# A change to a kernel

A Trainium2 kernel in raw Bass. Each change is traced through the code before it is run; then its result is given, and at the end why.

## The inputs

From the reference program:

~~~python
D_MODEL = 2048
BATCH = 1
SEQ = 256
DEPTH = 1
GDN_HEADS = 8
GDN_HEAD_DIM = 128
GDN_WIDTH = GDN_HEADS * GDN_HEAD_DIM
GDN_CONV = 4
GDN_CHUNK = 64
MOBA_HEADS = 8
MOBA_HEAD_DIM = 128
MOBA_WIDTH = MOBA_HEADS * MOBA_HEAD_DIM
MOBA_BLOCK = 256
MOBA_TOPK = 3
MOBA_Q_CHUNK = 16
REL_BUCKETS = 32
REL_MAX_DIST = 2048
D_FF = ((8 * D_MODEL // 3 + 255) // 256) * 256
PROJ_SPLITS = (GDN_WIDTH,) * 4 + (GDN_HEADS,) * 2 + (MOBA_WIDTH,) * 3 + (D_MODEL,) * 2
D_PROJ = sum(PROJ_SPLITS)
RMS_EPS = 1e-6
NEG_INF = -1e30
DEPTH_2 = 2
N_A = DEPTH_2 // 2
N_B = DEPTH_2 - N_A
A_QK_DIM = 128
A_V_DIM = 2 * A_QK_DIM
A_HEADS = D_MODEL // A_V_DIM
A_WIDTH = A_HEADS * A_V_DIM
B_HEAD_DIM = 128
B_HEADS = D_MODEL // B_HEAD_DIM
B_WIDTH = B_HEADS * B_HEAD_DIM
BLOCK = 128
NEG = -1e30
EPS = 1e-5
DN_ALPHA = (2.0 * DEPTH_2) ** 0.25
DN_BETA = (8.0 * DEPTH_2) ** -0.25
_drawn_inputs = setup_inputs
def setup_inputs(seed=0):
    out = dict(first_inputs(seed))
    for name, value in second_inputs(seed + 1).items():
        if name != "x":
            out[name + "_2"] = value
    return out
def setup_inputs(seed=0):
    import zlib
    import numpy as np
    out = dict(_drawn_inputs(seed))
    spreads = {}
    factors = {'q_norm_w': 4.722,
     'k_norm_w': 4.987,
     'b_mod_2': 5.634,
     'a_lam_q2_2': 2.698,
     'a_lam_k2_2': 8.0,
     'a_subln_g_2': 8.0,
     'kv_b_mod_2': 8.0}
    for name, (base, spread) in spreads.items():
        noise = np.random.default_rng([zlib.crc32(name.encode()), seed]).standard_normal(out[name].shape)
        drawn = base * np.exp(spread * noise) if base else spread * noise
        out[name] = __import__('jax').numpy.asarray(drawn.astype(out[name].dtype))
    for name, factor in factors.items():
        out[name] = (out[name] * factor).astype(out[name].dtype)
    return out
~~~

## The kernel

This version passes the check below. Parts that the changes do not touch are left out, as marked.

~~~python
import math
from contextlib import ExitStack
import numpy as np
import concourse.bass as bass
from concourse import mybir
F32 = mybir.dt.float32
F32R = mybir.dt.float32r
ALU = mybir.AluOpType
ACT = mybir.ActivationFunctionType
AX = mybir.AxisListType
ds = bass.ds
P = 128
T = 256
HALVES = T // P
D = 2048
KD = D // P
# ... lines 17 to 23 left out
H3 = 16
# ... lines 25 to 35 left out
IDENT, ONES, CAUSAL, DIST = 0, 128, 256, 384
# ... lines 37 to 73 left out
class Chain:
    def __init__(self, engine, sem):
        self.engine, self.sem, self.n = engine, sem, 0
    def inc(self, ins):
        ins.then_inc(self.sem, 1)
        self.n = self.n + 1
    def wait(self):
        self.engine.wait_ge(self.sem, self.n)
    def link(self, ins):
        self.inc(ins)
        self.wait()
def block_kernel(nc, x, norm_mix_w, w_in, conv_w, a_log, dt_bias, gdn_o_norm_w, q_norm_w, k_norm_w,
# ... lines 86 to 90 left out
    with ctx:
# ... lines 92 to 107 left out
        f_first = place("f_first", [P, H3, P], F32, at[0])
# ... lines 109 to 174 left out
        s_hi = slot("s_hi", 0, [P, KD, T], F32R)
        s_lo = slot("s_lo", 2, [P, KD, T], F32R)
# ... lines 177 to 180 left out
        s2_hi = slot("s2_hi", 6, [P, KD, T], F32R)
        s2_lo = slot("s2_lo", 8, [P, KD, T], F32R)
        q_f = slot("q_f", 0, [P, KD, T])
        gate_f = slot("gate_f", 2, [P, HALVES, D])
        f_rows = slot("f_rows", 12, [P, H3, T])
# ... lines 186 to 190 left out
        zf_sb = slot("zf_sb", 14, [P, 2, T], extra=6144)
# ... lines 192 to 207 left out
        operand_of = {"d": (s_hi, s_lo), "f": (s2_hi, s2_lo)}
        SS, RR, GCOL, BB, EGL, NEGA, ALOG, DTB = 0, 32, 64, 128, 144, 176, 177, 178
        LN_STATS, LN_MOMENTS = 336, 322
        E6, E5, QNS, BFC, MX, SUM, RCP, LAM, RELB, FCOL, CACT = (
            179, 180, 181, 182, 192, 256, 320, 384, 400, 416, 448)
        c_act = small[:, CACT:CACT + KD]
        def sm(col, n=1, p0=0, p1=P):
            return small[p0:p1, col:col + n]
# ... lines 216 to 227 left out
        ident = keep[:, IDENT:IDENT + P]
        ones = keep[:, ONES:ONES + P]
        bank = [ctx.enter_context(nc.psum_tensor(f"bank{b}", [P, COLS], F32)) for b in range(8)]
        acc = (bank[0:2], bank[2:4])
        TURN, SPARE, MODB = 4, 6, 7
# ... lines 233 to 235 left out
        f_scr = nc.dram_tensor("f_scr", (H3, T), F32).ap()
# ... lines 237 to 239 left out
        def vector_rows():
# ... lines 241 to 252 left out
            pairs += [
                (sm(ALOG, 1, 32, 32 + H1), a_log[0].unsqueeze(1)), (sm(DTB, 1, 32, 32 + H1), dt_bias[0].unsqueeze(1)),
                (sm(BFC, 1, 0, H3), kv_b_f_2.unsqueeze(1)),
# ... lines 256 to 270 left out
        act_own, dve_own = sem("act_own"), sem("dve_own")
        S = {}
        def signal(name):
            if name not in S:
                S[name] = sem(name)
            return S[name]
        PLAN = [
# ... lines 278 to 280 left out
            ("v3", 2, 16, 0), ("k3", 2, 16, 0), ("q3", 2, 16, 0), ("g3", 2, 16, 0), ("o3", 2, 16, 0),
        ]
        TURN_AHEAD = {"qkv": 8, "branch": H1 // 2 + H1, "ffn": 8, "v2": 8, "o2": 8, "v3": 8, "k3": 8, "o3": 8}
# ... lines 284 to 288 left out
        CUT_AHEAD = {"qkv": 8, "branch": H1 // 2, "ffn": 8, "v2": 8, "o2": 8, "v3": 8, "k3": 8, "o3": 8}
# ... lines 290 to 314 left out
        PACE = {"d": (3, 1, H2), "f": (3, 2, H3)}
# ... lines 316 to 334 left out
        SCORES_B = SPARE
# ... lines 336 to 338 left out
        def _(sp):
# ... lines 340 to 435 left out
            for name, w, col0 in (
                ("down", w_ffn_down[0], 0), ("v2", a_w_in_2[0], 2 * D), ("k2", a_w_in_2[0], D), ("q2", a_w_in_2[0], 0),
                ("g2", a_w_in_2[0], 3 * D), ("o2", a_w_out_2[0], 0), ("v3", kv_w_2, D), ("k3", kv_w_2, 0),
                ("q3", b_w_in_2[0], 0), ("g3", b_w_in_2[0], D), ("o3", b_w_out_2[0], 0),
# ... lines 440 to 451 left out
        def _(pe):
            def turn(n, src, bank_read=None, banks=(TURN, TURN + 1)):
# ... lines 454 to 458 left out
                for f in range(2):
                    for th in range(HALVES):
                        ins = pe.transpose(b[:, f * T + th * P:f * T + (th + 1) * P], src(f, th), ident)
# ... lines 462 to 554 left out
            def across_body(name, i, hi, lo, between=None, cut_by=None):
                pr = products[name]
                def due(j):
                    if between:
                        between(j)
                for x in range(2):
                    across_chunk(pr, i, x, hi, lo, due, cut_by)
            pe.wait_ge(signal("keep_in"), 16)
            pe.wait_ge(signal("mix_in"), 16)
            pe.transpose(bank[SPARE][:, 3 * P:3 * P + KD], rows[0:KD, 0], ident[0:KD, 0:KD]).then_inc(signal("mix_sum"), 1)
            def turn_first(q):
# ... lines 566 to 569 left out
                for f in range(2):
                    for th in range(HALVES):
                        ins = pe.transpose(b[:, f * T + th * P:f * T + (th + 1) * P],
                                           xn[:, th, (2 * q + f) * P:(2 * q + f + 1) * P], ident)
# ... lines 574 to 576 left out
            def turn_rows():
                pe.wait_ge(signal("vectors_in"), 16 * (len(vector_rows()) - 1))
                for n, r in enumerate(ROWS_USED):
                    ins = pe.transpose(bank[SPARE][:, n * P:n * P + r], rows[0:r, n], ident[0:r, 0:r])
                ins.then_inc(signal("cols_sum"), 1)
            def thin(wh, wl, hi, lo):
                o = bank[SPARE][:, 0:T]
# ... lines 584 to 598 left out
            across_body("qkv", 0, u_hi, u_lo, first_due, {q: q + 1 for q in range(8)})
            pe.wait_ge(signal("cols_set"), 3)
            for i in range(1, products["qkv"].bodies):
                across_body("qkv", i, u_hi, u_lo)
# ... lines 603 to 610 left out
            def delta_net():
# ... lines 612 to 614 left out
                sums, over_roots = bank[SPARE][0:2 * H1, 0:T], gates8[0:2 * H1, 1]
                placed = 0
                for at_ in range(2, NORM_SLOTS):
# ... lines 618 to 624 left out
                    for r in NORMED_AT.get(at_, ()):
# ... lines 626 to 630 left out
                        for f in range(2):
                            b = 2 * r + f
                            ins = pe.matmul(bank[TURN + r % 2][:, f * T:(f + 1) * T],
                                            ident[0:2 * H1, b:b + 1].broadcast_to([2 * H1, P]), over_roots, start=True, stop=True)
                        ins.then_inc(signal("roots_placed"), 1)
                        placed = placed + 1
                    if at_ == 12:
                        pe.wait_ge(signal("rows32_in"), 16)
                        for th in range(HALVES):
                            ins = pe.transpose(bank[SPARE][:, th * 32:(th + 1) * 32], g_rows32[0:32, th * P:(th + 1) * P],
                                               ident[0:32, 0:32])
                        ins.then_inc(signal("cols_sum"), 1)
# ... lines 643 to 647 left out
                pe.matmul(bank[SPARE][0:H1, 0:T], small[0:BUCKETS, RELB:RELB + H1], early[0:BUCKETS, ONEHOT:ONEHOT + T],
# ... lines 649 to 682 left out
            def turn_probs_b(h):
# ... lines 684 to 686 left out
                for c in range(3):
                    ins = pe.transpose(bank[PROBS_T][:, c * P:(c + 1) * P], probs[:, h % 4, c * P:(c + 1) * P], ident)
# ... lines 689 to 699 left out
            def delta_group(hg):
                pe.wait_ge(signal("normed"), 8 if hg else 4)
                for g in range(4):
# ... lines 703 to 705 left out
                    for h in range(HG):
                        b = conv_out[:, (1 + g // 2) * H1 + HG * hg + h, th * P:(th + 1) * P]
                        ins = pe.transpose(bank[4 + g % 2][:, h * P:(h + 1) * P], b, ident)
# ... lines 709 to 873 left out
            def mod_columns(n):
                r0, r1 = ((0, 48), (48, 128))[n]
                pe.wait_ge(signal("mod_rows_in"), 16 * (n + 1))
                pe.transpose(bank[SPARE][:, 0:r1 - r0], mod_rows[0:r1 - r0, :], ident[0:r1 - r0, 0:r1 - r0]).then_inc(
# ... lines 878 to 892 left out
            def turn_probs(p, h, src):
# ... lines 894 to 896 left out
                for c in range(3):
                    ins = pe.transpose(bank[PROBS_T][:, c * P:(c + 1) * P], src[:, c * P:(c + 1) * P], ident)
# ... lines 899 to 903 left out
                b, pt = bank[OUTS], work_t[:, h % 2]
                v = [v_sb[:, th, h * width:(h + 1) * width] for th in range(HALVES)]
                pe.matmul(b[:, 0:width], pt[:, 0:P], v[0], start=True, stop=True)
                pe.matmul(b[:, width:2 * width], pt[:, P:T], v[0], start=True, stop=False)
                pe.matmul(b[:, width:2 * width], pt[:, T:3 * P], v[1], start=False, stop=True).then_inc(
                    signal(p + "_out"), 1)
            def turn_outputs(pr, p, block_of, n, c):
                pe.wait_ge(signal("o_gated"), 4 * n + c + 1)
                scores = PACE[p][2] * (2 if p == "d" else 1)
                turn_all(pr.ahead0 + 2 * c, 2, lambda f, th: block_of(outputs_of[p], 4 * c + f, th),
                         None if c else lambda q: (signal(p + "_biased"), scores), SCORES)
            def gate_product(name, p, width, parts, out_turn):
                pr = products[name]
                for i in range(pr.bodies):
                    def due(j, i=i):
                        slot = i * pr.units + j
                        if slot in OUT_TURNS:
                            out_turn(OUT_TURNS.index(slot))
                        if p == "d" and slot == 1:
                            pe.wait_ge(turn_free, pr.ahead0)
                            rest_of_mods()
                        for h in heads_at(p, slot, 0):
                            for c in range(parts):
                                scores2(p, parts * h + c)
                        for h in heads_at(p, slot, 4):
                            if h == 0:
                                pe.wait_ge(turn_free, pr.ahead0)
                                pe.wait_ge(mod_copied, 3)
                            turn_probs(p, h, work[:, parts * h % 4])
                        for h in heads_at(p, slot, 6):
                            attend2(p, h, width)
                    plain_body(name, i, *operand_of[p], due)
            def second_out(name, p, out_turn, between=None):
                pr = products[name]
                for i in range(pr.bodies):
                    def due(j, i=i):
                        if i == 0 and j == 2:
                            out_turn(3)
                        if between:
                            between(i, j)
                    plain_body(name, i, *operand_of[p], due,
                               {2 * c: pr.ahead0 + 2 * c + 2 for c in range(4)} if i == 0 else None)
            pe.wait_ge(signal("modc_ready"), 1)
            pe.matmul(bank[SPARE][:, 128:130], ones, small[:, LAM:LAM + 2], start=True, stop=True).then_inc(
                signal("lam_sum"), 1)
            plain_body("v2", 0, s_hi, s_lo, lambda j: j == 2 and last_x("down", "v2"), {6: products["v2"].turn0})
            plain_body("v2", 1, s_hi, s_lo)
            for i in range(2):
                across_body("k2", i, s_hi, s_lo)
            for i in range(2):
                across_body("q2", i, s_hi, s_lo)
            pe.wait_ge(signal("lam_exp"), 1)
            pe.wait_ge(mod_copied, 2)
            def wide_heads(o, f, th):
                first = f // 2 * 2 * T + th * T + f % 2 * P
                return o[:, first:first + P]
            def out_turn_d(c):
                turn_outputs(products["o2"], "d", wide_heads, 0, c)
            gate_product("g2", "d", 2 * DH, 2, out_turn_d)
            def columns_due(i, j):
                if i == 0 and j == 6:
                    mod_columns(1)
            second_out("o2", "d", out_turn_d, columns_due)
            pe.wait_ge(signal("d_out_copied"), H2)
            pr = products["v3"]
            def turn_normed(c):
                pe.wait_ge(signal("ln_out"), HALVES * (c + 1))
                turn_x(products["v3"], c, lambda q: (signal("h_odd"), c) if q else (signal("h_block"), 8 + c))
            turn_normed(0)
            turn_normed(1)
            for i in range(2):
                def due(j, i=i):
                    if i == 0 and j < 2:
                        turn_normed(2 + j)
                    if i == 0 and j == 8:
                        pe.wait_ge(signal("ws_split"), 2)
                        thin(ws2_hi, ws2_lo, s_hi, s_lo).then_inc(signal("logits"), 1)
                    for c in range(4):
                        if i * products["v3"].units + j == S2_SLOTS[c]:
                            turn_x(products["k3"], c)
# ... lines 984 to 999 stand in the diff
            second_out("o3", "f", out_turn_f)
        def bc_rows(ap, n):
            return bass.AP(ap.tensor, ap.offset, [[0, P], [T, n], [1, T]])
        def bc_vector(ap):
            return bass.AP(ap.tensor, ap.offset, [[0, P], [1, ap.shape[-1]]])
        @block.scalar
        def _(act):
            own = Chain(act, act_own)
            def split(pr, i, j):
                n0 = pr.unit0 + RING + j
                s = j % RING
                act.wait_ge(w_landed[s], i * (4 * pr.units) + 16 * (n0 // RING + 1))
                act.wait_ge(w_used, i * pr.units + (n0 - RING + 1))
                act.copy(w_hi[:, s], raw[:, s]).then_inc(hi_done, 1)
            def body(name, i, drain, between=None, limit=UNITS, finish=None):
                pr = products[name]
                half = pr.units // 2
                for j in range(pr.units):
                    if between:
                        between(j)
                    if finish and j == pr.units - 2:
                        finish()
                    if not isinstance(i, int) or pr.unit0 + i * pr.units + RING + j < limit:
                        split(pr, i, j)
                    if j % half == half - 1 and not (finish and j == pr.units - 1):
                        act.wait_ge(w_used, i * pr.units + (pr.unit0 + j + 1))
                        drain(pr, i, j // half)
            def nothing(pr, i, x):
                pass
            def mod_rows_of(n0, chunks):
                return mods[n0 * 4:(n0 + chunks) * 4, :].rearrange("r (q c) -> (r q) c", c=SQ)
            def first_mods():
                act.wait_ge(mod_sum, 1)
                act.copy(gemv_row[:].rearrange("p b c -> p (b c)"), bank[MODB][:, 0:2 * SQ]).then_inc(mod_copied, 1)
                last = (MOD_FIRST - 2 * BATCH) * COLS // SQ
                act.copy(gemv_last[0:last], bank[MODB][0:last, 2 * SQ:3 * SQ]).then_inc(mod_copied, 1)
                act.wait_ge(mod_copied, 2)
                for b in range(2):
                    act.dma_start(mod_rows_of(b * BATCH, BATCH), gemv_row[:, b]).then_inc(mod_stored, 16)
                act.dma_start(mod_rows_of(2 * BATCH, MOD_FIRST - 2 * BATCH), gemv_last[0:last]).then_inc(mod_stored, 16)
            def rest_of_mods():
                rows_used = REST * COLS // SQ
                act.wait_ge(mod_sum, 2)
                act.copy(gemv_row[0:rows_used].rearrange("p b c -> p (b c)"), bank[PROBS_T][0:rows_used, 0:2 * SQ]).then_inc(
                    mod_copied, 1)
                act.wait_ge(mod_copied, 3)
                for b in range(2):
                    act.dma_start(mod_rows_of(MOD_FIRST + b * REST, REST), gemv_row[0:rows_used, b]).then_inc(mod_stored, 16)
            def hi_of_turn(n, parity, dst, scale_col=None, banks=(TURN, TURN + 1)):
                act.wait_ge(turned, n + 1)
                b = bank[banks[parity]]
                if scale_col is None:
                    act.copy(dst, b[:].rearrange("p (f t) -> p f t", f=2)).then_inc(turn_hi, 1)
                    return
                for f in range(2):
                    ins = act.activation(dst[:, f], b[:, f * T:(f + 1) * T], ACT.Copy, scale=cols[:, scale_col + f:scale_col + f + 1])
                ins.then_inc(turn_hi, 1)
            def his_of_stage(pr, i, x, dst):
                for q in range(2):
                    hi_of_turn(i * pr.turns + (pr.turn0 + q), q, dst[:, ds(i * 4 + 2 * q, 2)])
            def root(n, src, dst, scale, eps_col, what):
                act.activation(dst, src, ACT.Sqrt, bias=sm(eps_col, 1, 0, src.shape[0]), scale=scale).then_inc(signal(what), 1)
            act.wait_ge(signal("constants_set"), 1)
            own.link(act.activation(sm(RCP + 62), sm(E6), ACT.Sqrt, bias=sm(E6)))
            for th in range(HALVES):
                act.wait_ge(x_in[th], 16)
                own.inc(act.activation(xn[:, th], xs[:, th], ACT.Square, accum_out=sm(SS + th)))
            own.wait()
            root(0, sm(SS, HALVES), sm(RR, HALVES), 1.0 / D, E6, "root_x")
            def first_high(j):
                act.wait_ge(w_landed[j], 16)
                act.copy(w_hi[:, j], raw[:, j]).then_inc(hi_done, 1)
            def operand_high(q):
                hi_of_turn(q, q % 4, u_hi[:, 2 * q:2 * q + 2], MIX_W + 2 * q, FIRST_BANKS)
            first_high(0)
            act.wait_ge(signal("cols_set"), 1)
            for q in range(4):
                operand_high(q)
                if q < 3:
                    first_high(q + 1)
# ... lines 1080 to 1101 left out
            def decay_gates(j):
                if j == 8:
                    act.wait_ge(signal("logits"), 1)
                    own.inc(act.activation(gates8[0:H1, 0], bank[SPARE][0:H1, 0:T], ACT.Sigmoid))
# ... lines 1106 to 1110 left out
                if j == 11:
                    act.wait_ge(signal("g_summed"), 1)
                    own.inc(act.activation(gates8[hd, 3], gates8[hd, 3], ACT.Exp))
# ... lines 1114 to 1141 left out
            def delta_net():
                yield
                for at_ in range(1, NORM_SLOTS):
# ... lines 1145 to 1154 left out
                    if at_ == 7:
                        act.wait_ge(signal("sq_sum"), 8)
                        act.wait_ge(signal("g_summed"), 1)
                        root(0, bank[SPARE][0:2 * H1, 0:T], gates8[0:2 * H1, 1], 1.0, E6, "root_done")
# ... lines 1159 to 1366 left out
            def v3_operand(q):
# ... lines 1368 to 1374 left out
                act.copy(s_hi[:, 2 * q:2 * q + 2], blocks).then_inc(turn_hi, 1)
# ... lines 1376 to 1385 left out
            for i in range(2):
                def between(j, i=i):
# ... lines 1388 to 1393 left out
                    for c in chunks_due(products["down"], i, j - 1):
                        high_of_h(0, 2 * c, s_hi)
                        high_of_h(0, 2 * c + 1, s_hi)
# ... lines 1397 to 1447 left out
            def gate_product(name, p, width, parts, out):
                pr = products[name]
                for i in range(pr.bodies):
                    def between(j, i=i):
# ... lines 1452 to 1462 left out
                        for h in heads_at(p, slot, 7):
                            act.wait_ge(signal(p + "_out"), h + 1)
                            if p == "d":
                                for th in range(HALVES):
                                    own.inc(act.activation(ln_junk[:, th * T:(th + 1) * T], bank[OUTS][:, th * T:(th + 1) * T],
# ... lines 1468 to 1474 left out
            act.activation(sm(LAM, 2), bank[SPARE][:, 128:130], ACT.Exp).then_inc(signal("lam_exp"), 1)
            act.dma_start(subln_bc[:], bc_vector(a_subln_g_2)).then_inc(signal("subln_in"), 16)
            act.dma_start(dist[:], keep_const[:, DIST:DIST + T]).then_inc(signal("dist_in"), 16)
            def last_h(j):
                if j == 4:
                    high_of_h(0, 6, s_hi)
                    high_of_h(0, 7, s_hi)
# ... lines 1482 to 1487 left out
            act.dma_start(ws2_raw[:], kv_w_2[:, 2 * D:2 * D + H3].rearrange("(t p) n -> p t n", p=P)).then_inc(
                signal("ws_in"), 16)
            def forget_weights(i, j):
                if i == 0 and j == 7:
                    act.wait_ge(signal("ws_in"), 32)
                    act.wait_ge(signal("ws_zero"), 2)
                    act.copy(ws2_hi[:, :, 0:H3], ws2_raw[:]).then_inc(signal("ws_high"), 1)
# ... lines 1495 to 1498 left out
            for i in range(2):
                def between(j, i=i):
# ... lines 1501 to 1506 left out
                    for c in range(4):
                        if i * products["v3"].units + j == S2_SLOTS[c] + 2:
                            high_of_h(2, 2 * c, s2_hi)
                            high_of_h(2, 2 * c + 1, s2_hi)
                body("v3", i, value_drain, between)
            act.wait_ge(signal("forget_arg"), 1)
            own.link(act.activation(zf_sb[0:H3, 0], zf_sb[0:H3, 0], ACT.Exp))
            act.activation(zf_sb[0:H3, 0], zf_sb[0:H3, 0], ACT.Ln, bias=1.0).then_inc(signal("forget_log"), 1)
            act.wait_ge(signal("f_ready"), 1)
            act.dma_start(f_scr, zf_sb[0:H3, 0]).then_inc(signal("f_stored"), 16)
            across_product("k3", k_t, 1.0)
            act.wait_ge(signal("f_stored"), 16)
            act.wait_ge(signal("x_weighted"), HALVES)
            act.dma_start(f_rows[:], bc_rows(f_scr, H3)).then_inc(signal("f_in"), 16)
            act.dma_start(f_first[:], bass.AP(f_scr.tensor, f_scr.offset, [[0, P], [T, H3], [1, P]])).then_inc(
                signal("f_in"), 16)
            across_product("q3", q_f, SCALE)
# ... lines 1524 to 1526 left out
        def _(dve):
# ... lines 1528 to 1607 left out
            dve.tensor_copy(cols[:, 0:KD], bank[SPARE][:, 3 * P:3 * P + KD]).then_inc(signal("cols_set"), 1)
# ... lines 1609 to 1623 left out
            def first_due(j):
# ... lines 1625 to 1627 left out
                if j == 5:
                    dve.wait_ge(signal("cols_sum"), 1)
                    for n, r in enumerate(ROWS_USED):
                        first = 0 if n else KD
                        ins = dve.tensor_copy(cols[:, n * P + first:n * P + r], bank[SPARE][:, n * P + first:n * P + r])
                    ins.then_inc(signal("cols_set"), 1)
                    dve.wait_ge(signal("cols_set"), 2)
                if j == 6:
                    dve.wait_ge(signal("keep_in"), 16)
                    dve.tensor_reduce(quads[:], ident.rearrange("p (q c) -> p c q", c=SQ), AX.X, ALU.add).then_inc(
# ... lines 1638 to 1671 left out
            def decay_gates(j):
                if j == 7:
                    logits = bank[SPARE][hd, 0:T]
# ... lines 1675 to 1712 left out
            def delta_net():
                yield from rest(3)
                placed = 0
                for at_ in range(3, NORM_SLOTS):
# ... lines 1717 to 1725 left out
                    if at_ == 13:
                        dve.wait_ge(signal("cols_sum"), 2)
                        dve.tensor_copy(small[:, GCOL:GCOL + 64], bank[SPARE][:, 0:64]).then_inc(signal("cols_set"), 1)
                        dve.wait_ge(signal("cols_set"), 4)
                        for th in range(HALVES):
                            own.inc(dve.tensor_tensor(sm(BB + th * H1, H1), per_token(th, 0), per_token(th, 3), ALU.mult))
# ... lines 1732 to 1738 left out
                def over_root(th):
                    own.inc(dve.tensor_tensor(o_gdn[:, :, th], o_gdn[:, :, th], over_free(sm(RR + th * H1, H1), DH), ALU.mult))
# ... lines 1741 to 1752 left out
                dve.tensor_copy(rel_rows[0:H1, 0:T], bank[SPARE][0:H1, 0:T]).then_inc(signal("rel_ready"), 1)
# ... lines 1754 to 1793 left out
            def maxima(p, a, src):
                c = MX + 2 * a
                own.inc(dve.tensor_reduce(sm(c), src[:, 0:P], AX.X, ALU.max))
# ... lines 1797 to 1811 left out
            def delta_group(hg):
# ... lines 1813 to 1818 left out
                for q in range(2):
                    rr = rows_of_chunk(q)
                    own.inc(dve.tensor_tensor(decay[rr], chunk_columns(g_rows[:], q)[rr], g_col[rr], ALU.subtract))
# ... lines 1822 to 1824 left out
                for g in range(4):
# ... lines 1826 to 1834 left out
                    if g == 3:
                        dve.wait_ge(signal("decay_exp"), hg + 1)
                        own.inc(dve.tensor_tensor(decay[:], decay[:], over_blocks(early[:, INCL:INCL + CHUNK]), ALU.mult))
# ... lines 1838 to 1845 left out
                for q in range(2):
                    rr = rows_of_chunk(q)
                    own.inc(dve.tensor_tensor(l_t[rr], l_t[rr], chunk_columns(beta_rows[:], q)[rr], ALU.mult))
# ... lines 1849 to 1888 left out
                for n in range(1, T // CHUNK):
# ... lines 1890 to 1905 left out
                    elif hg:
# ... lines 1907 to 1909 left out
                        for th in range(HALVES):
                            z = z_sb[:, th].rearrange("p (h c) -> p h c", c=DH)
                            own.inc(dve.tensor_tensor(z, z, over_heads(onorm_bc[:], H1), ALU.mult))
# ... lines 1913 to 1986 left out
            def mod_columns(n):
                r0, r1 = ((0, 48), (48, 128))[n]
                dve.wait_ge(signal("modc_sum"), n + 1)
                if n == 0:
                    own.link(dve.tensor_tensor(modc[:, 0:48], bank[SPARE][:, 0:48], cols[:, B_MOD:B_MOD + 48], ALU.add))
# ... lines 1992 to 1994 left out
                own.inc(dve.tensor_tensor(modc[:, 48:96], bank[SPARE][:, 0:48], cols[:, B_MOD + 48:B_MOD + 96], ALU.add))
                own.link(dve.tensor_tensor(modc[:, 96:128], bank[SPARE][:, 48:80], cols[:, KV_B:KV_B + 32], ALU.add))
# ... lines 1997 to 2010 left out
            def block_low(q):
                dve.wait_ge(turn_hi, products["v3"].cut_ahead0 + q + 1)
                dve.tensor_tensor(s_lo[:, 2 * q:2 * q + 2], h_stage(q), s_hi[:, 2 * q:2 * q + 2].bitcast(F32),
# ... lines 2014 to 2028 left out
            for i in range(2):
                def between(j, i=i):
# ... lines 2031 to 2037 left out
                    for c in chunks_due(pr, i, j - 2):
                        h_low(products["v2"], 2 * c, s_hi, s_lo)
                        h_low(products["v2"], 2 * c + 1, s_hi, s_lo)
# ... lines 2041 to 2051 left out
            def residual_drain(pr, i, x, ths=range(HALVES)):
# ... lines 2053 to 2061 left out
                for th in ths:
                    dve.wait_ge(signal("x_mixed"), 8 * layer + 2 * chunk + th + 1)
                    own.inc(dve.bn_stats(sm(LN_STATS + 24 * th + 6 * chunk, 6), xs[:, th, chunk * COLS:(chunk + 1) * COLS]))
# ... lines 2065 to 2069 left out
            def layer_tail(name, p, layer, extra=None):
# ... lines 2071 to 2089 left out
                def last_of_x():
# ... lines 2091 to 2093 left out
                    if layer:
                        dve.wait_ge(signal("moments"), HALVES + 1)
                        dve.wait_ge(signal("ln_in"), 64)
                        own.inc(centred(0, slice(0, D)))
# ... lines 2098 to 2113 left out
                own.inc(centred(1, parts[0]))
# ... lines 2115 to 2150 left out
            def output_norm(h):
# ... lines 2152 to 2154 left out
                for a in (2 * h, 2 * h + 1):
                    o = outputs_of["d"][:, a * 2 * DH:(a + 1) * 2 * DH]
                    own.inc(dve.scalar_tensor_tensor(out=o, in0=o, scalar=sm(RR + a), in1=subln_bc[:], op0=ALU.mult, op1=ALU.mult))
            def decayed(h):
# ... lines 2159 to 2162 left out
                dve.scalar_tensor_tensor(out=s[:, 0:P], in0=b[:, 0:P], scalar=sm(FCOL + h), in1=f_first[:, h],
                                         op0=ALU.add, op1=ALU.subtract)
                dve.scalar_tensor_tensor(out=s[:, P:3 * P], in0=b[:, P:3 * P], scalar=sm(FCOL + H3 + h), in1=f_rows[:, h],
# ... lines 2166 to 2178 left out
            def gate_product(name, p, width, gate_slots, out):
# ... lines 2180 to 2200 left out
                            if p == "f":
                                dve.wait_ge(signal("f_out_copied"), (c + 1) * COLS // width)
                            gate_outputs(pr, p, c, width)
                    body(name, i, nothing, between)
                if p == "f":
                    dve.wait_ge(signal("f_out_copied"), H3)
                for c in range(len(gate_slots), 2 * pr.bodies):
                    gate_outputs(pr, p, c, width)
            dve.wait_ge(signal("lam_exp"), 1)
            own.link(dve.tensor_tensor(sm(LAM), sm(LAM + 1), sm(LAM), ALU.subtract))
            own.link(dve.tensor_scalar(sm(LAM), sm(LAM), -LAM_INIT, None, ALU.add))
            dve.wait_ge(signal("subln_in"), 16)
            own.link(dve.tensor_scalar(subln_bc[:], subln_bc[:], 1.0 - LAM_INIT, None, ALU.mult))
            dve.wait_ge(signal("dist_in"), 16)
            def last_h(j):
                if j == 3:
                    h_pair(products["v2"], 0, 6)
                    h_pair(products["v2"], 0, 7)
                if j == 4:
                    h_low(products["v2"], 6, s_hi, s_lo)
                    h_low(products["v2"], 7, s_hi, s_lo)
            body("v2", 0, value_drain, last_h)
            body("v2", 1, value_drain)
            plain("k2", across(k_t, 1.0))
            plain("q2", across(q_d, SCALE))
            gate_product("g2", "d", 2 * DH, OUT_GATES, "o2")
            def o2_due(i, j):
                if i == 0 and j == 6:
                    dve.memset(ws2_hi[:].bitcast(F32), 0.0)
                if i == 0 and j == 7:
                    dve.memset(ws2_lo[:].bitcast(F32), 0.0).then_inc(signal("ws_zero"), 1)
                if i == 0 and j == 8:
                    mod_columns(1)
                if i == 0 and j == 9:
                    dve.wait_ge(signal("ws_high"), 2)
                    dve.tensor_tensor(ws2_lo[:, :, 0:H3], ws2_raw[:], ws2_hi[:, :, 0:H3].bitcast(F32), ALU.subtract).then_inc(
                        signal("ws_split"), 1)
            layer_tail("o2", "d", 0, o2_due)
            o2 = products["o2"]
            normalized(0)
            normalized(1)
            even_block(0)
            split(o2, o2.bodies - 1, o2.units - 2)
            block_low(0)
            split(o2, o2.bodies - 1, o2.units - 1)
            for i in range(2):
                def between(j, i=i):
                    if i == 0 and j == 0:
                        even_block(2)
                        block_low(1)
                        normalized(2)
                        block_low(2)
                    if i == 0 and j == 1:
                        normalized(3)
                        even_block(4)
                        block_low(3)
                    if i == 0 and j == 2:
                        block_low(4)
                        even_block(6)
                        block_low(5)
                    if i == 0 and j == 3:
                        block_low(6)
                        block_low(7)
                    slot = i * products["v3"].units + j
                    for c in range(4):
                        for q in (2 * c, 2 * c + 1):
                            if slot == S2_SLOTS[c] + 1:
                                h_pair(products["k3"], 2, q)
                            if slot == S2_SLOTS[c] + 3:
                                h_low(products["k3"], q, s2_hi, s2_lo)
                body("v3", i, value_drain, between)
            dve.wait_ge(signal("logits"), 2)
            z = bank[SPARE][0:H3, 0:T]
            own.inc(dve.tensor_scalar(zf_sb[0:H3, 0], z, sm(BFC, 1, 0, H3), 0.0, ALU.add, ALU.max))
            own.link(dve.tensor_scalar(zf_sb[0:H3, 1], z, sm(BFC, 1, 0, H3), 0.0, ALU.add, ALU.min))
            dve.tensor_tensor(zf_sb[0:H3, 0], zf_sb[0:H3, 1], zf_sb[0:H3, 0], ALU.subtract).then_inc(signal("forget_arg"), 1)
            dve.wait_ge(signal("forget_log"), 1)
            own.link(dve.tensor_tensor(zf_sb[0:H3, 1], zf_sb[0:H3, 1], zf_sb[0:H3, 0], ALU.subtract))
            dve.tensor_tensor_scan(zf_sb[0:H3, 0], keep[0:H3, ONES:ONES + 1].broadcast_to([H3, T]), zf_sb[0:H3, 1], 0.0,
                                   ALU.mult, ALU.add).then_inc(signal("f_ready"), 1)
# ... lines 2281 to 2289 stand in the diff
                        shifted_x(j // 4).then_inc(signal("x_weighted"), 1)
                body("k3", i, across(k_t, 1.0), between)
            causal = keep[:, CAUSAL:CAUSAL + P].unsqueeze(1).broadcast_to([P, 4, P])
            def later_keys_far(j):
                if j == 0:
                    dve.wait_ge(signal("f_in"), 32)
                if j < 8:
# ... lines 2297 to 2302 stand in the diff
            gate_product("g3", "f", DH, OUT_GATES, "o3")
            layer_tail("o3", "f", 1)
_INS = ["x", "norm_mix_w", "w_in", "conv_w", "a_log", "dt_bias", "gdn_o_norm_w", "q_norm_w", "k_norm_w", "rel_bias",
        "w_branch_gdn", "w_branch_moba", "w_out", "norm_ffn_w", "w_ffn_gate", "w_ffn_up", "w_ffn_down", "c_2", "w_mod_2",
        "b_mod_2", "ln_g_2", "ln_b_2", "a_w_in_2", "a_w_out_2", "a_lam_q1_2", "a_lam_k1_2", "a_lam_q2_2", "a_lam_k2_2",
        "a_subln_g_2", "kv_w_mod_2", "kv_b_mod_2", "kv_w_2", "kv_b_f_2", "b_w_in_2", "b_w_out_2"]
def kernel(**inputs):
    import concourse.bacc as bacc
    from concourse.bass_utils import run_bass_kernel_spmd
    nc = bacc.Bacc("TRN2", target_bir_lowering=False, num_devices=1)
    keep, early = shape_constants()
    given = {name: np.ascontiguousarray(inputs[name]) for name in _INS}
    given["keep_const"], given["early_const"] = keep, early
    arrays, args = {}, []
    for name, a in given.items():
        arrays[f"in_{name}"] = a
        args.append(nc.dram_tensor(f"in_{name}", a.shape, mybir.dt.from_np(a.dtype), kind="ExternalInput").ap())
    args.append(nc.dram_tensor("out_x", (1, T, D), F32, kind="ExternalOutput").ap())
    block_kernel(nc, *args)
    result = run_bass_kernel_spmd(nc, [arrays], core_ids=[0])
    return result.results[0]["out_x"]
~~~

## The check

Each version is built for the chip and then run in the instruction-level simulator with its race detector on. The run must end, and the outputs must be finite and agree with the reference within bounds. A version can fail by a data race, a semaphore race, a deadlock, NaN or inf, wrong values, a read of memory that it has not written, or a refusal by the build. The simulator fills memory that was never written with NaN and refuses most reads of bytes that still belong to an earlier tile. The race detector takes semaphore waits and drains, with what follows from them, as order. Queue order serves between TensorE's matmuls and transposes, except in the row-tile case below; on another engine it does not order a compute instruction's write after an earlier compute instruction's read, whatever the distance. It also counts as data races, when nothing orders them, two engines on one PSUM bank and 32-partition quadrant, reads included; two matmuls from different row tiles of one tiling mode into one bank and quadrant; and two Pool instructions in which different Q7 cores both read or both write the same 16 partitions, the cores being counted from each operand's start partition. A wait on an engine's compute instruction covers its earlier compute instructions. Most reads of SBUF or PSUM bytes last written under another tensor's name are refused, padding included.

## Change 1, to the kernel above

~~~diff
--- before.py
+++ after.py
@@ -984,16 +984,16 @@
                 plain_body("v3", i, s_hi, s_lo, due, {q: pr.ahead0 + q + 1 for q in range(8)} if i == 0 else None)
             pe.wait_ge(turn_free, products["k3"].turn0)
             for i in range(2):
-                def fcols_due(j, i=i):
-                    if i == 0 and j == 8:
-                        pe.wait_ge(signal("f_ready"), 1)
-                        for th in range(HALVES):
-                            ins = pe.transpose(bank[SPARE][:, th * H3:(th + 1) * H3], zf_sb[0:H3, 0, th * P:(th + 1) * P],
-                                               ident[0:H3, 0:H3])
-                        ins.then_inc(signal("cols_sum"), 1)
-                across_body("k3", i, s_hi, s_lo, fcols_due)
-            for i in range(2):
-                across_body("q3", i, s2_hi, s2_lo)
+                across_body("k3", i, s_hi, s_lo)
+            def fcols_due(j):
+                if j == 12:
+                    pe.wait_ge(signal("f_ready"), 1)
+                    for th in range(HALVES):
+                        ins = pe.transpose(bank[SPARE][:, th * H3:(th + 1) * H3], zf_sb[0:H3, 0, th * P:(th + 1) * P],
+                                           ident[0:H3, 0:H3])
+                    ins.then_inc(signal("cols_sum"), 1)
+            across_body("q3", 0, s2_hi, s2_lo)
+            across_body("q3", 1, s2_hi, s2_lo, fcols_due)
             def out_turn_f(c):
                 turn_outputs(products["o3"], "f", lambda o, f, th: o[:, f * T + th * P:f * T + (th + 1) * P], 1, c)
             gate_product("g3", "f", DH, 1, out_turn_f)
@@ -2281,9 +2281,6 @@
             dve.wait_ge(signal("ln_in"), 32)
             for i in range(2):
                 def between(j, i=i):
-                    if i == 0 and j == 9:
-                        dve.wait_ge(signal("cols_sum"), 3)
-                        own.link(dve.tensor_copy(sm(FCOL, 2 * H3), bank[SPARE][:, 0:2 * H3]))
                     if i == 1 and j in (0, 4):
                         weighted_x(j // 4)
                     if i == 1 and j in (2, 6):
@@ -2297,6 +2294,9 @@
                     hs = slice(4 * (j // 2), 4 * (j // 2) + 4)
                     rows_of = f_rows[:, hs, P:T] if j % 2 else f_first[:, hs]
                     own.inc(dve.tensor_tensor(rows_of, rows_of, causal, ALU.subtract))
+                if j == 14:
+                    dve.wait_ge(signal("cols_sum"), 3)
+                    own.inc(dve.tensor_copy(sm(FCOL, 2 * H3), bank[SPARE][:, 0:2 * H3]))
             body("q3", 0, across(q_f, SCALE))
             body("q3", 1, across(q_f, SCALE), later_keys_far)
             own.wait()
~~~

### Trace

1. The diff, hunk by hunk.
 - Tensor engine, k3: `fcols_due` is removed. It held a wait on `f_ready`, two transposes of `zf_sb` into `bank[SPARE]` columns 0-31, and the increment of `cols_sum`.
 - Tensor engine, q3: the same block now runs in body 1 at `j == 12`.
 - Vector, k3: the wait `cols_sum >= 3` and the linked copy `bank[SPARE][:, 0:32]` -> `sm(FCOL, 32)` are removed from body 0, `j == 9`.
 - Vector, q3: `later_keys_far` gains the wait and the copy at `j == 14`, with `own.inc` in place of `own.link`.

2. Does `cols_sum` still count right? The increments are `turn_rows` (1), `at_ == 12` of `delta_net` (2) and `fcols_due` (3). With i removed, `fcols_due` is passed only to body 1 of q3, so it fires once. The vector waits are 1, 2 and 3 in order. No later wait expects 4, so this closes.

3. Are the new indices reached? PLAN has `("k3", 2, 16, 0)` and `("q3", 2, 16, 0)`: two bodies of 16 units. In k3 the old hook fired at `j == 8`, beyond the first chunk's 0-7, so `due` receives the body's unit number and 12 occurs. On vector, `later_keys_far` goes to `body("q3", 1, ...)`, whose j runs 0-15. Trips 0-7 subtract `causal`, trips 8-13 do nothing, and trip 14 copies.

4. Can the new wait close a cycle?
 - ScalarE's wait `i * (4 * pr.units) + 16 * (n0 // RING + 1)` gives each slot 16 * units / RING = 4 * units per body, so RING is 4.
 - A split at j prepares unit j + 4. Unit 12 of q3 body 1 therefore needs the split at j = 8, and vector at j = 14 has already issued splits to j = 13, preparing unit 17, which is unit 1 of g3.
 - The second chunk's accumulator was freed by the drain of body 0 at j = 15. The drain at j = 7 of body 1 is also behind.
 - `f_ready` is incremented before k3 begins on vector.
 The tensor engine reaches 12 without anything from vector past 14. No deadlock appears.

5. Is `zf_sb` still valid at the later transpose?
 - `tensor_tensor_scan(zf_sb[0:H3, 0], ...)` writes it and increments `f_ready`, on which the transposes wait. The DMA to `f_scr` only reads it.
 - `zf_sb` starts at slot 14, byte 6144, and is 2 * 256 * 4 = 2048 bytes, ending at 8192.
 - `f_rows` is 16 * 256 * 4 = 16384 bytes from slot 12. The pairs `s_hi`/`s_lo` at 0/2 and `s2_hi`/`s2_lo` at 6/8, each 16384 bytes, put slots 8192 apart, so `f_rows` ends where slot 14 begins.
 - `f_first` sits at `at[0]`, whose value is left out, as are other tenants of slot 14. No printed line in k3 or q3 writes these bytes.

6. Are the transposes legal, and do they meet an earlier user of bank 6? SPARE is 6. Input is 16 partitions by 128, identity 16 by 16, output [128, 16] fp32 at columns 0-15 and 16-31. The last vector reads of bank 6 are the two `tensor_scalar` on `z`, before `f_ready`. The accumulators are banks 0-3, so open groups keep their bits; the Trainium skill's PSUM page limits a first matmul's clearing to its own bank. This side closes.

7. Is FCOL written before use? The copy fills columns 416-447, and `CACT` begins at 448. The maxima span 192-223 and RELB 400-407. After the body `own.wait()` covers the new `own.inc`, then `gate_product("g3", ...)` calls `decayed`, which reads `sm(FCOL + h)` and `sm(FCOL + H3 + h)`. Replacing link with inc is safe.

8. Who next writes bank 6? It is one of the two banks of `SCORES`, which g3's scores use. Formerly the copy sat in k3 body 0, and any tensor wait on a later vector split or drain covered it. Now it lies two units before the end of q3. Is there still a wait between the copy and the first score in bank 6?

9. The waits that the tensor engine needs up to g3:
 - After `across_body("q3", 1, ...)` comes only the definition of `out_turn_f`, then `gate_product("g3", "f", DH, 1, out_turn_f)`. No wait on `own` or on a copy signal is printed.
 - Unit 15 of q3 needs the vector split at j = 11. Units 0, 1 and 2 of g3 need the splits at j = 12, 13 and 14. Only the split at 14 follows the copy in vector's order.
 - The first g3 chunk needs `acc[0]`, freed by q3 body 1's drain at j = 7, before the copy. The drain at j = 15 would cover the copy, but it frees the accumulator for g3's second chunk, from slot 8.
 - Data for the first heads comes from q3 body 0, drained before body 1, so the operands do not by themselves demand the drain at 15.

10. When does the first score reach bank 6? `PACE` gives `"f": (3, 2, H3)`. Sixteen heads with a lag of 7 must fit 32 slots, which suits two heads per three slots and puts heads 0 and 1 in the first slots. `due` issues the first of them behind unit 1, and units 0 and 1 need splits 12 and 13 only. The bodies of `heads_at` and `scores2` are left out; a wait in `scores2` on q3's final drain would close this.

11. Is tensor queue order enough? It orders the scores after the transposes. It does not order them after a vector read. The Trainium skill's PSUM page says that a TensorE write and a VectorE read in one bank and quadrant at once raise a collision, even at different addresses. On the printed waits, head 1's matmul into bank 6 can run while vector has not finished `tensor_copy(sm(FCOL, 2 * H3), bank[SPARE][:, 0:2 * H3])`. For "d" the code put `pe.wait_ge(signal("lam_exp"), 1)` before the gate product, after ScalarE's read of this bank; "f" gets no counterpart for the moved copy.

12. Weighing: counts, slots, FCOL order and progress close. The remaining fault is the release of bank 6 to g3's scores, for which no printed wait follows the copy at j = 14. It would be met as a PSUM race between TensorE and VectorE before any wrong value. It is not certain, because the waits inside `scores2` are left out. The forecast is a data race.

Verdict before the run: it fails with a data race (chance of passing: 42 in 100).

### Result

The version failed with a data race.

~~~text
PsumBankConflict: PSUM bank conflict (core 0): PE WRITE(bank6) and the earlier DVE READ(bank6) both use PSUM bank 6, partitions 0-31, and nothing orders them: the earlier instruction is DVE instruction #2099 and engine PE is only synchronized with DVE instructions through #2098.
Prior Instruction I-22503 : DVE TensorCopy wait:S[cols_sum]>=3 out=[dt.float32@small_56_set+416:[[464, 128], [1, 32]]] in=[dt.float32@bank6_set:[[512, 128], [1, 32]]]  update:S[dve_own]++1
Current Instruction I-14214 :  PE Matmult out=[dt.float32@bank6_set:[[512, 128], [1, 128]]] in=[dt.float32@k_t_125_set:[[4096, 128], [1, 128]], dt.float32@q_f_128_set:[[4096, 128], [1, 128]]] start_tensor_calc=True stop_tensor_calc=True tile_size=(128, 128) tile_position=(0, 0) 
~~~

## Trying a fix

Steps 8 to 11 found this: DVE #2099 is the FCOL copy at `j == 14`, reading bank 6; PE, synchronized only through #2098, starts a g3 score there. Moving transposes and copy to 8 and 10 lets unit 15's need for split 11 release the bank.

~~~diff
--- before.py
+++ after.py
@@ -987,5 +987,5 @@
                 across_body("k3", i, s_hi, s_lo)
             def fcols_due(j):
-                if j == 12:
+                if j == 8:
                     pe.wait_ge(signal("f_ready"), 1)
                     for th in range(HALVES):
@@ -2295,5 +2295,5 @@
                     rows_of = f_rows[:, hs, P:T] if j % 2 else f_first[:, hs]
                     own.inc(dve.tensor_tensor(rows_of, rows_of, causal, ALU.subtract))
-                if j == 14:
+                if j == 10:
                     dve.wait_ge(signal("cols_sum"), 3)
                     own.inc(dve.tensor_copy(sm(FCOL, 2 * H3), bank[SPARE][:, 0:2 * H3]))
~~~

The copy now precedes the vector split at j = 11, which the tensor engine needs for unit 15 of q3, before any g3 score. Transposes at 8 need only the split at j = 4, so the wait at 10 closes no cycle. Counts and space stay as they were, and `own.wait()` still covers FCOL. The remaining risk is a hidden second fault or a left-out wait that differs from the one derived; a pass is likely. Chance of passing: 88 in 100.

The patched version passed the check.

The pass confirms that the earlier copy closes the reported race with no second fault that the check finds; the patched version was not run on a chip. The patch cures the fault. It moves the read four units earlier within q3's last body and adds no wait or semaphore. The two hunks were not tested apart. The vector body and the tensor engine's wait for its splits stand in left-out lines; the try takes their form from ScalarE's printed `split` and `body`, and the pass bears out that the copy is covered. The forecast's "need only the split at j = 4" is too narrow: the transposes also wait for `f_ready`.

## Why change 1 failed

The rule comes from the check and the message: two engines on one bank and quadrant need an order. Before the change, the copy in k3's body 0 was followed by vector splits and drains that the tensor engine had to wait for long before g3.

A run on the chip can be harmed: the Trainium skill's PSUM page gives `PSUM_COLLISION` and wrong reads when such accesses overlap. Whether they would overlap is not run.

The trace in hindsight. Step 9 decided it: "Only the split at 14 follows the copy" among the splits for g3's units 0 to 2. Recounted, RING 4, the split at 13 for unit 17 and FCOL's 416-447 all hold. One detail, in step 11, is false: "head 1's matmul". The message prints an offset where there is one (`small_56_set+416`) and none on `q_f`, which in its `[P, KD, T]` layout is head 0, so the score caught in bank 6 is head 0's. Which head goes to which bank stands in left-out lines, and the placing of heads 0 and 1 in the first slots, in step 10, is a guess from `PACE`. The result settles the doubt about `scores2`: whatever waits stand there, none covers the copy for this score. The pass of the patched version shows no deadlock for its own, earlier placement; it does not test step 4's placement at 12 and 14.

To carry over. When a PSUM access is moved later, find the next access by another engine to that bank and quadrant, and check that a wait before it, direct or through other waits such as those of the prefetch ring, covers the moved access; a wait on the instruction just before the moved one does not.
